# A change to a kernel

A Trainium2 kernel in raw Bass. Each change is traced through the code before it is run; then its result is given, and at the end why.

## The inputs

From the reference program:

~~~python
D_MODEL = 1024
BATCH = 1
SEQ = 256
DEPTH = 2
CTX_LEN = 256
GRID_W = 64
N_DIR = 2
N_BRANCH = 3
BRANCH_WIDTH = 512
RMS_EPS = 1e-6
NEG_INF = -1e30
RWKV_HEAD = 64
RWKV_HEADS = BRANCH_WIDTH // RWKV_HEAD
RWKV_DECAY_LORA = 64
RWKV_A_LORA = 64
RWKV_V_LORA = 32
RWKV_G_LORA = 128
RWKV_LNX_EPS = 64e-5
NA_HEAD = 64
NA_HEADS = BRANCH_WIDTH // NA_HEAD
NA_WIN_R = 8
NA_WIN_C = 16
NA_QC = 16
NA_BAND = NA_QC + NA_WIN_C
NA_NCB = GRID_W // NA_QC
MLSTM_HEADS = 4
MLSTM_DQK = 64
MLSTM_DV = BRANCH_WIDTH // MLSTM_HEADS
MLSTM_CHUNK = 64
GATE_CAP = 15.0
ROPE_ROT = MLSTM_DQK // 4
ROPE_BASE = 10000.0
N_EXPERTS = 64
TOP_K = 8
N_GROUPS = 8
TOPK_GROUPS = 4
D_EXPERT = 128
D_SHARED = 256
ROUTED_SCALE = 2.5
RWKV_COLS = 3 * BRANCH_WIDTH + N_DIR * RWKV_DECAY_LORA + N_DIR * RWKV_A_LORA + RWKV_G_LORA
NA_COLS = 3 * BRANCH_WIDTH
MLSTM_QK = MLSTM_HEADS * MLSTM_DQK
MLSTM_COLS = 2 * MLSTM_QK + 2 * BRANCH_WIDTH + 2 * N_DIR * MLSTM_HEADS
GATE_COLS = N_BRANCH * D_MODEL
~~~

The reference program's inputs, by name, type and shape:

~~~text
x: float32 [1, 256, 1024]
c: float32 [1, 1024]
ctx: float32 [1, 256, 1024]
c_ctx: float32 [1024]
w_ada: float32 [2, 1024, 6144]
b_ada: float32 [2, 6144]
norm1_g: float32 [2, 1024]
norm2_g: float32 [2, 1024]
w_in: float32 [2, 1024, 8080]
rw_mu: float32 [2, 1920]
rw_w0: float32 [2, 2, 512]
rw_w2: float32 [2, 2, 64, 512]
rw_a0: float32 [2, 2, 512]
rw_a2: float32 [2, 2, 64, 512]
rw_k_k: float32 [2, 512]
rw_k_a: float32 [2, 512]
rw_r_k: float32 [2, 8, 64]
rw_g2: float32 [2, 128, 512]
rw_lnx_g: float32 [2, 512]
rw_lnx_b: float32 [2, 512]
rw_v0: float32 [1, 512]
rw_v1: float32 [1, 512, 32]
rw_v2: float32 [1, 32, 512]
na_qn_g: float32 [2, 64]
na_kn_g: float32 [2, 64]
na_rpb: float32 [2, 8, 15, 31]
ml_i_bias: float32 [2, 2, 4]
ml_f_bias: float32 [2, 2, 4]
ml_norm_g: float32 [2, 512]
w_branch: float32 [2, 3, 512, 1024]
w_out: float32 [2, 1024, 1024]
moe_router: float32 [2, 1024, 64]
moe_bias: float32 [2, 64]
moe_w_gate: float32 [2, 64, 1024, 128]
moe_w_up: float32 [2, 64, 1024, 128]
moe_w_down: float32 [2, 64, 128, 1024]
sh_w_gate: float32 [2, 1024, 256]
sh_w_up: float32 [2, 1024, 256]
sh_w_down: float32 [2, 256, 1024]
~~~

## The kernel

This version passes the check below. Parts that the changes do not touch are left out, as marked.

~~~python
from contextlib import ExitStack
import numpy as np
import concourse.bass as bass
from concourse import mybir
F32 = mybir.dt.float32
U32 = mybir.dt.uint32
ALU = mybir.AluOpType
ACT = mybir.ActivationFunctionType
AX = mybir.AxisListType
P = 128
D = 1024
KD = D // P
SEQ = 256
# ... lines 14 to 16 left out
C = 512
KC = C // P
GRID_W = 64
HD = 64
HEADS = C // HD
L = 64
# ... lines 23 to 26 left out
E_ROUTED = 64
# ... lines 28 to 38 left out
DECAY = float(np.exp(-0.5))
LEVELS = (1, 2, 4, 8, 16, 32)
R_T, K_T, V_T, WD_T, AD_T, GD_T, GATE_T = 0, 4, 8, 12, 13, 14, 15
# ... lines 42 to 44 left out
    at = 0
# ... lines 46 to 54 left out
    at = 0
# ... lines 56 to 63 left out
def constants():
    c = np.zeros((P, NCST), np.float32)
    def put(name, a):
        at, n = CST[name]
# ... lines 68 to 70 left out
    half = np.arange(P) // HD
# ... lines 72 to 89 left out
    for d in range(2):
        lev = []
# ... lines 92 to 100 left out
    row = np.arange(P)[:, None]
# ... lines 102 to 113 left out
    def __init__(self, sem, base=0):
        self.sem = sem
# ... lines 116 to 120 left out
class Kit:
# ... lines 122 to 138 left out
    def cst(self, name, rows=P):
        at, n = CST[name]
        return self.cst_sb[0:rows, at:at + n]
    def par(self, l, name, rows=P):
        at, n = PAR[name]
        return self.par_sb[0:rows, l * NPAR + at:l * NPAR + at + n]
def stage_modulation(nc, k):
# ... lines 146 to 148 left out
    with ExitStack() as ctx:
# ... lines 150 to 153 left out
        row = ctx.enter_context(nc.sbuf_tensor("mod_row", [2, 6 * D], F32))
        ps = ctx.enter_context(nc.psum_tensor("mod_ps", [P, 2, 512], F32))
        psT = ctx.enter_context(nc.psum_tensor("modT_ps", [P, 512], F32))
        with nc.Block() as block:
# ... lines 158 to 173 left out
            def _(act):
                act.wait_ge(cst_in.sem, cst_in.at(48))
                act.activation(sg[:], cv[:], ACT.Sigmoid).then_inc(silu.sem, 1)
                for l in range(DEPTH):
                    if l:
                        act.wait_ge(turned.sem, turned.at(l))
# ... lines 180 to 185 left out
            def _(pe):
                pe.wait_ge(silu.sem, silu.at(2))
                for l in range(DEPTH):
# ... lines 189 to 202 left out
                    last.then_inc(turned.sem, 1)
            @block.vector
            def _(dve):
                dve.wait_ge(silu.sem, silu.at(1))
                dve.tensor_tensor(sv[:], sg[:], cv[:], ALU.mult).then_inc(silu.sem, 1)
                for l in range(DEPTH):
                    dve.wait_ge(turned.sem, turned.at(l + 1))
# ... lines 210 to 223 left out
def stage_norm(nc, k, l, which, x, h, t0, x_source=None):
    sq_done, sum_done, root_done, scaled, h_done, x_in = k.signals(
        "norm_sq", "norm_sum", "norm_root", "norm_scaled", "norm_h", "norm_x_in")
    N = T - t0
    shift, scale = (0, 1) if which == 1 else (3, 4)
    with ExitStack() as ctx:
        tmp = ctx.enter_context(nc.sbuf_tensor(f"norm_tmp{l}{which}", [P, KD, T], F32))
        rstd = ctx.enter_context(nc.sbuf_tensor(f"norm_rstd{l}{which}", [P, T], F32))
        ps = ctx.enter_context(nc.psum_tensor(f"norm_ps{l}{which}", [P, 512], F32))
        with nc.Block(no_gpsimd_drain=True) as block:
# ... lines 234 to 239 left out
            def _(act):
# ... lines 241 to 247 left out
                for c in range(KD):
                    act.wait_ge(scaled.sem, scaled.at(c + 1))
                    for s in range(2):
                        if s * CTX >= t0:
                            last = act.activation(h[:, c, s * CTX:(s + 1) * CTX], tmp[:, c, s * CTX:(s + 1) * CTX],
                                                  ACT.Identity,
                                                  scale=k.mod[:, l, s, scale * KD + c:scale * KD + c + 1],
# ... lines 255 to 273 left out
def stage_projection(nc, k, l, h, pr, pn, vna, vml):
# ... lines 275 to 277 left out
    with ExitStack() as ctx:
        ring = ctx.enter_context(nc.sbuf_tensor(f"win_ring{l}", [P, 2, KD, 512], F32))
        ps = ctx.enter_context(nc.psum_tensor(f"win_ps{l}", [P, 8, 512], F32))
        with nc.Block() as block:
# ... lines 282 to 319 left out
            def _(act):
                for half, dst in enumerate((pr, pn)):
                    with act.Fori(0, 2) as i:
                        for b in range(8):
                            act.wait_ge(tile_done.sem, tile_done.at(16 * half + b + 1) + i * 8)
                            act.activation(dst[:, bass.ds(i * 8 + b, 1)].rearrange("p a t -> p (a t)"), ps[:, b],
                                           ACT.Copy).then_inc(tile_out.sem, 1)
                for j, dst in enumerate((vna, vml)):
                    for tt in range(4):
                        act.wait_ge(tile_done.sem, tile_done.at(NBLK * 4 + j * 4 + tt + 1))
                        act.activation(dst[:, tt], ps[:, j * 4 + tt], ACT.Copy).then_inc(tile_out.sem, 1)
        for s, n in zip((win0, win1, tile_done, tile_out, h_saved), (80, 80, 40, 48, 16)):
            s.advance(n)
def stage_attention(nc, k, l, pn, vna):
# ... lines 334 to 342 left out
    with ExitStack() as ctx:
# ... lines 344 to 355 left out
        with nc.Block(no_gpsimd_drain=True) as block:
# ... lines 357 to 361 left out
            def _(act):
# ... lines 363 to 375 left out
                for u in range(NU + 2):
# ... lines 377 to 380 left out
                    if u >= 2:
# ... lines 382 to 385 left out
                        act.activation(pt[:, u % 2, 0:n], psT[:, u % 2, 0:n], ACT.Copy).then_inc(pt_out.sem, 1)
# ... lines 387 to 468 left out
def stage_mlstm(nc, k, l, pr, pn, vml):
# ... lines 470 to 474 left out
    with ExitStack() as ctx:
# ... lines 476 to 483 left out
        F = sb("F", [8, T])
# ... lines 485 to 497 left out
        psA = pp("psA", [P, 3, 512])
# ... lines 499 to 505 left out
        with nc.Block(no_gpsimd_drain=True) as block:
# ... lines 507 to 510 left out
            def _(act):
# ... lines 512 to 525 left out
                for u, (h, d) in enumerate(units):
# ... lines 527 to 530 left out
                    act.activation(bs[:], psB[:], ACT.Copy).then_inc(bs_done.sem, 1)
# ... lines 532 to 551 left out
            def _(dve):
# ... lines 553 to 577 left out
                dve.tensor_scalar(gc[:], g[:, 0:CTX], F[:, CTX - 1:CTX], None, ALU.add).then_inc(b_done.sem, 1)
# ... lines 579 to 620 left out
            def _(pe):
# ... lines 622 to 627 left out
                for i in range(6):
                    src = g[:, i * P:(i + 1) * P] if i < 4 else gc[:, (i - 4) * P:(i - 3) * P]
                    last = pe.transpose(psM[:, 1, i * 8:(i + 1) * 8], src, k.cst("ident", 8)[:, 0:8])
# ... lines 631 to 633 left out
                for u, (h, d) in enumerate(units):
# ... lines 635 to 639 left out
                    if d == 0:
                        for i in range(2):
                            pe.matmul(psA[:, i], pn[r:r + HD, kt, i * P:(i + 1) * P], pn[r:r + HD, qt],
                                      start=True, stop=True)
                        for i in range(2):
                            last = pe.matmul(psA[:, 2, i * SEQ:(i + 1) * SEQ],
# ... lines 646 to 650 left out
                    for ps, lhs in ((psN, lambda i: vml[:, i, h * P:(h + 1) * P]), (psD, lambda i: k.cst("ones"))):
# ... lines 652 to 659 left out
                    if d == 1:
# ... lines 661 to 663 left out
                        pe.matmul(psM[:, 0], k.cst("ones"), hd[:], start=True, stop=True).then_inc(hsum_done.sem, 1)
# ... lines 665 to 669 left out
def stage_rwkv_features(nc, k, l, pr, sg, aa, kk, ka, g):
# ... lines 671 to 674 left out
    NT = 15
# ... lines 676 to 679 left out
    with ExitStack() as ctx:
# ... lines 681 to 683 left out
        m1 = sb("m1", [P, NT])
        mh = sb("mh", [P, NT])
# ... lines 686 to 693 left out
        ps = ctx.enter_context(nc.psum_tensor(f"rf_ps{l}", [P, 4, 512], F32))
# ... lines 695 to 698 left out
        with nc.Block(no_gpsimd_drain=True) as block:
            @block.sync
            def _(sp):
# ... lines 702 to 704 left out
                else:
                    sp.wait_ge(shifted.sem, shifted.at(NT))
# ... lines 707 to 709 left out
            def _(act):
                act.wait_ge(mix_done.sem, mix_done.at(1))
                for i in range(NT):
                    act.wait_ge(sum_done.sem, sum_done.at(i + 1))
                    act.activation(pr[:, i], pr[:, i], ACT.Identity, scale=m1[:, i:i + 1]).then_inc(own_done.sem, 1)
                act.wait_ge(shifted.sem, shifted.at(NT))
                act.activation(pr[:, WD_T], pr[:, WD_T], ACT.Tanh).then_inc(act_done.sem, 1)
                act.activation(pr[:, GD_T], pr[:, GD_T], ACT.Sigmoid).then_inc(act_done.sem, 1)
                for n, (kind, d, c) in enumerate(jobs):
# ... lines 719 to 722 left out
                    elif kind == "a":
                        last = act.activation(aa[:, d, c], ps[:, n % 4], ACT.Sigmoid,
                                              bias=k.par(l, "a0")[:, d * KC + c:d * KC + c + 1])
                    elif kind == "g":
                        last = act.activation(g[:, c], ps[:, n % 4], ACT.Copy)
                    elif kind == "v1":
                        last = act.activation(low[:], ps[0:32, n % 4], ACT.Copy)
# ... lines 730 to 738 left out
            def _(dve):
# ... lines 740 to 749 left out
                for i in range(NT):
# ... lines 751 to 757 left out
                finish(NT - 1)
# ... lines 759 to 787 left out
            def _(pe):
                pe.wait_ge(w_in.sem, w_in.at(16))
                pe.wait_ge(act_done.sem, act_done.at(2))
                for n, (kind, d, c) in enumerate(jobs):
# ... lines 792 to 798 left out
                    elif kind == "g":
                        last = pe.matmul(o, g2[:, c * P:(c + 1) * P], pr[:, GD_T], start=True, stop=True)
                    elif kind == "v1":
                        for i in range(KC):
                            last = pe.matmul(ps[0:32, n % 4], v1[:, i], pr[:, V_T + i], start=i == 0, stop=i == KC - 1)
                    else:
                        if c == 0:
                            pe.wait_ge(lora_out.sem, lora_out.at(n))
                        last = pe.matmul(o, v2[:, c * P:(c + 1) * P], low[:], start=True, stop=True)
                    last.then_inc(lora_done.sem, 1)
                for c in range(KC):
                    pe.wait_ge(ksq_done.sem, ksq_done.at(c + 1))
                    if c >= 2:
                        pe.wait_ge(kroot_done.sem, kroot_done.at(c - 1))
                    pe.matmul(psK[:, c % 2], k.cst("blk"), sq[:, c % 2], start=True, stop=True
                              ).then_inc(ksum_done.sem, 1)
        for x, n in zip((w_in, mix_done, sum_done, own_done, shifted, act_done, lora_done, lora_out, vf_moved,
                         ksq_done, ksum_done, kroot_done, kk_done),
                        (16, 1, NT, NT, NT, 2, len(jobs), len(jobs), 16, KC, KC, KC, KC)):
            x.advance(n)
# ... lines 819 to 825 stand in the diff
    NCH = SEQ // L
    with ExitStack() as ctx:
        def sb(name, shape):
            return [ctx.enter_context(nc.sbuf_tensor(f"sc_{name}{l}{d}", shape, F32)) for d in range(2)]
        sgs = sb("sgs", [P, KC, L])
        F = sb("F", [P, KC, L])
        E = sb("E", [P, KC, L])
        R = sb("R", [P, KC, L])
        Z = sb("Z", [P, KC, L])
        vst = sb("vst", [P, KC, L])
        ex = sb("ex", [P, 4, KC, L])
        bb, kd, S2 = E, R, Z
        ra = [sb("ra", [P, KC, 2, L]),
              [pn[:, NK_T + d].rearrange("p (c a n) -> p c a n", c=KC, a=2) for d in range(2)]]
        hat = sb("hat", [P, KC, 3, L])
        pri = sb("pri", [P, KC, 3, L])
        M = sb("M", [P, 2, KC, P])
        at = sb("at", [P, KC, L])
        cm = [pr[:, WD_T:WD_T + 3].rearrange("p a (b c n) -> p (a b) c n", b=2, c=KC),
              ctx.enter_context(nc.sbuf_tensor(f"sc_cm{l}", [P, 6, KC, L], F32))[:]]
        N = sb("N", [P, KC, L])
        NT = sb("NT", [P, KC, L])
        XI = sb("XI", [P, KC, L])
        bk = sb("bk", [P, HEADS, L])
        uv = sb("uv", [P, HEADS, L])
        rhs = sb("rhsb", [P, KC, L])
        S = sb("S", [P, KC, L])
        wl = [sb(f"wl{b}", [P, KC]) for b in range(2)]
        ps = [ctx.enter_context(nc.psum_tensor(f"sc_ps{l}{d}", [P, 4, 512], F32)) for d in range(2)]
        def half(d, bank, i):
            return ps[d][:, bank, i * 256:(i + 1) * 256].rearrange("p (c n) -> p c n", c=KC)
        psA = [ps[d][:, 0:2].rearrange("p b (h n) -> p b h n", n=P) for d in range(2)]
        psX = [half(d, 0, 0) for d in range(2)]
        psN = [half(d, 0, 1) for d in range(2)]
        psNT = [half(d, 1, 0) for d in range(2)]
# ... lines 861 to 867 stand in the diff
        def columns(d, seg, i):
            return bass.ds(seg * SEQ + (i * L if d == 0 else (NCH - 1) * L - i * L), L)
        def w(eng, d, name, seg, i, n=1):
            s, m = sem[d][name], per_step[name]
            eng.wait_ge(s.sem, s.at(n) + (seg * NCH + i) * m)
        eye = k.cst("eye").unsqueeze(1).broadcast_to([P, KC, L])
# ... lines 874 to 909 stand in the diff
                        act.activation(uv[d][HD:P, 1:HEADS:2], psU[d][HD:P], ACT.Copy).then_inc(sem[d]["uout"].sem, 1)
                    for d in range(2):
                        w(act, d, "sy", seg, i)
# ... lines 913 to 919 stand in the diff
            def _(dve):
                for d in range(2):
                    dve.memset(S[d][:], 0.0).then_inc(sem[d]["state"].sem, 1)
                    dve.memset(k.scratch[:, d:d + 1], 0.0).then_inc(sem[d]["yout"].sem, 1)
                dve.drain()
                def cumulate(d, seg, i):
                    col = columns(d, seg, i)
                    dve.tensor_copy(sgs[d][:], sg[:, d, :, col])
                    dve.tensor_copy(vst[d][:], pr[:, V_T:V_T + KC, col])
                    dve.drain()
                    dve.tensor_tensor_scan(F[d][:].rearrange("p c n -> p (c n)"), k.cst("reset"),
                                           sgs[d][:].rearrange("p c n -> p (c n)"), 0.0, ALU.mult, ALU.add)
                    dve.drain()
                    dve.tensor_tensor(R[d][:], F[d][:, :, L - 1:L].broadcast_to([P, KC, L]), F[d][:], ALU.subtract)
                    dve.tensor_tensor(E[d][:], F[d][:], sgs[d][:], ALU.subtract)
                    dve.drain()
                    dve.tensor_tensor(Z[d][:], R[d][:], sgs[d][:], ALU.add).then_inc(sem[d]["gates"].sem, 1)
                def operands(d, seg, i):
                    col = columns(d, seg, i)
                    o_ra = ra[i % 2][d]
                    w(dve, d, "exps", seg, i)
                    dve.tensor_tensor(bb[d][:], kk[:, :, col], aa[:, d, :, col], ALU.mult)
                    dve.tensor_tensor(kd[d][:], ka[:, :, col], aa[:, d, :, col], ALU.mult)
                    dve.drain()
                    dve.tensor_tensor(kd[d][:], kd[d][:], pr[:, K_T:K_T + KC, col], ALU.add)
                    dve.tensor_tensor(o_ra[:, :, 0], pr[:, R_T:R_T + KC, col], ex[d][:, 0], ALU.mult)
                    dve.scalar_tensor_tensor(out=o_ra[:, :, 1], in0=kk[:, :, col], scalar=-1.0,
                                             in1=ex[d][:, 1], op0=ALU.mult, op1=ALU.mult)
                    dve.drain()
                    for o, e in ((hat, 2), (pri, 3)):
                        dve.tensor_tensor(o[d][:, :, 0], bb[d][:], ex[d][:, e], ALU.mult)
                        dve.tensor_tensor(o[d][:, :, 1], kd[d][:], ex[d][:, e], ALU.mult)
# ... lines 952 to 998 stand in the diff
                    for d in range(2):
                        w(dve, d, "sy", seg, i)
                        dve.tensor_tensor(S[d][:], S2[d][:], psS[d], ALU.add).then_inc(sem[d]["state"].sem, 1)
                    dve.drain()
                with dve.Fori(0, 2) as seg:
                    for d in range(2):
                        cumulate(d, seg, 0)
                    for d in range(2):
                        operands(d, seg, 0)
                    for i in range(NCH):
                        step(seg, i)
            @block.tensor
            def _(pe):
                heads = [(h, h // 2, (h % 2) * HD) for h in range(HEADS)]
                def wp(d, name, seg, i, n=1):
                    w(pe, d, name, seg, i, n)
                    pe.sem_inc(waited.sem, 1)
                def step(seg, i):
                    for d in range(2):
                        w(pe, d, "feats", seg, i)
                        for h, hp, r in heads:
                            o = h % 2
                            last = pe.matmul(psA[d][:, o, hp], hat[d][r:r + HD, hp, o:o + 2].rearrange("p a n -> p (a n)"),
                                             ra[i % 2][d][r:r + HD, hp].rearrange("p a n -> p (a n)"), start=True, stop=True)
                        last.then_inc(sem[d]["mats"].sem, 1)
# ... lines 1024 to 1044 stand in the diff
                                                 pri[d][r:r + HD, hp, o:o + 2].rearrange("p a n -> p (a n)"),
                                                 k.cst("ident")[r:r + HD, r:r + HD])
                                for h, hp, r in heads:
                                    q = HD - r
# ... lines 1049 to 1055 stand in the diff
                                if m < 5:
                                    pe.matmul(psN[d][r:r + HD, hp], NT[d][r:r + HD, hp], XI[d][r:r + HD, hp],
                                              start=True, stop=True)
                                last = pe.matmul(psNT[d][r:r + HD, hp], XI[d][r:r + HD, hp], NT[d][r:r + HD, hp],
                                                 start=True, stop=True)
                            last.then_inc(sem[d]["nn"].sem, 1)
# ... lines 1062 to 1072 stand in the diff
                        wp(d, "nout", seg, i, 5)
                        for h, hp, r in heads:
                            last = pe.matmul(psU[d][r:r + HD, hp], NT[d][r:r + HD, hp], rhs[d][r:r + HD, hp],
                                             start=True, stop=True)
                        last.then_inc(sem[d]["u"].sem, 1)
                    for d in range(2):
                        wp(d, "uout", seg, i)
                        for h, hp, r in heads:
                            pe.matmul(psS[d][r:r + HD, hp], bk[d][:, h], uv[d][:, h], start=True, stop=True)
                        for h, hp, r in heads:
                            pe.matmul(psY[d][r:r + HD, hp], S[d][r:r + HD, hp], ra[i % 2][d][r:r + HD, hp, 0],
                                      start=hp == 0, stop=False)
                        for h, hp, r in heads:
                            last = pe.matmul(psY[d][r:r + HD, hp], uv[d][:, h], M[d][:, h % 2, hp, 0:L],
                                             start=False, stop=hp == KC - 1)
                        last.then_inc(sem[d]["sy"].sem, 1)
                with pe.Fori(0, 2) as seg:
                    for i in range(NCH):
                        step(seg, i)
        for d in range(2):
            for n in names:
                sem[d][n].advance(per_step[n] * 2 * NCH + (n in ("state", "yout")))
def stage_rwkv_readout(nc, k, l, pr, aa, ka, g, y):
    (y_sum, mean_ps, cen, sq_done, var_ps, root_done, bon_in, bon_ps, out_done) = k.signals(
        "ro_ysum", "ro_mean", "ro_centred", "ro_sq", "ro_var", "ro_root", "ro_bonus_in", "ro_bonus", "ro_out")
    with ExitStack() as ctx:
# ... lines 1099 to 1102 left out
        psV = ctx.enter_context(nc.psum_tensor(f"ro_psV{l}", [P, 2, 512], F32))
        psB = ctx.enter_context(nc.psum_tensor(f"ro_psB{l}", [P, 2, 512], F32))
        with nc.Block(no_gpsimd_drain=True) as block:
# ... lines 1106 to 1138 left out
            def _(act):
                for c in range(KC):
# ... lines 1141 to 1147 left out
                    act.activation(root[:, c % 2], psV[:, c % 2], ACT.Sqrt, scale=1.0 / HD, bias=k.cst("eps")[:, 1:2]
                                   ).then_inc(root_done.sem, 1)
            @block.tensor
            def _(pe):
                for c in range(KC):
# ... lines 1153 to 1155 left out
                    pe.matmul(psM[:, c % 2], k.cst("blk"), y[:, 0, c], start=True, stop=True).then_inc(mean_ps.sem, 1)
# ... lines 1157 to 1159 left out
                    pe.matmul(psB[:, c % 2], k.cst("blk"), bon[:, c % 2], start=True, stop=True
# ... lines 1161 to 1164 left out
                    pe.matmul(psV[:, c % 2], k.cst("blk"), sq[:, c % 2], start=True, stop=True).then_inc(var_ps.sem, 1)
        for x in (y_sum, mean_ps, cen, sq_done, var_ps, root_done, bon_in, bon_ps, out_done):
            x.advance(KC)
def stage_merge(nc, k, l, pr, pn, x, h, t0, x_source):
    N = T - t0
# ... lines 1170 to 1174 left out
    with ExitStack() as ctx:
# ... lines 1176 to 1183 left out
        with nc.Block(no_gpsimd_drain=True) as block:
# ... lines 1185 to 1205 left out
            def _(pe):
                pe.wait_ge(hx_in.sem, hx_in.at(16))
                with pe.Fori(0, KD // 2) as i:
                    for j in range(2):
                        pe.wait_ge(ring_in[j].sem, ring_in[j].at(16) + i * 16)
                        pe.wait_ge(y_used.sem, y_used.at(1 + j) + i * 2)
                        for b in range(3):
                            for c in range(KD):
                                last = pe.matmul(psG[:, b, 0:N], ring[:, j, b * KD + c], h[:, c, t0:T],
                                                 start=c == 0, stop=c == KD - 1)
                            last.then_inc(g_done.sem, 1)
                        for b in range(3):
                            for c in range(KC):
                                last = pe.matmul(psY[:, b, 0:N], ring[:, j, 3 * KD + b * KC + c], branch[b](c),
# ... lines 1220 to 1223 left out
                for m in range(KD):
                    if m >= 2:
                        pe.wait_ge(x_done.sem, x_done.at(m - 1))
                    for c in range(KD):
                        last = pe.matmul(psO[:, m % 2, 0:N], wo[:, c, m * P:(m + 1) * P], mg[:, c, t0:T],
# ... lines 1229 to 1231 left out
            def _(act):
                with act.Fori(0, KD // 2) as i:
                    for j in range(2):
                        act.wait_ge(y_used.sem, y_used.at(1 + j) + i * 2)
                        for b in range(3):
                            act.wait_ge(g_done.sem, g_done.at(3 * j + b + 1) + i * 6)
                            act.activation(gate[:, b, 0:N], psG[:, b, 0:N], ACT.Sigmoid).then_inc(g_out.sem, 1)
            @block.vector
            def _(dve):
                with dve.Fori(0, KD // 2) as i:
                    for j in range(2):
                        for b in range(3):
                            dve.wait_ge(g_out.sem, g_out.at(3 * j + b + 1) + i * 6)
                            dve.wait_ge(y_done.sem, y_done.at(3 * j + b + 1) + i * 6)
                            dve.tensor_tensor(gate[:, b, 0:N], gate[:, b, 0:N], psY[:, b, 0:N], ALU.mult)
                        dve.drain()
                        dve.tensor_tensor(gate[:, 0, 0:N], gate[:, 0, 0:N], gate[:, 1, 0:N], ALU.add)
                        dve.drain()
                        dve.tensor_tensor(mg[:, bass.ds(i * 2 + j, 1), t0:T].rearrange("p a t -> p (a t)"),
                                          gate[:, 0, 0:N], gate[:, 2, 0:N], ALU.add).then_inc(merged.sem, 1)
# ... lines 1252 to 1265 left out
def stage_dispatch(nc, k, l, x, h, t0, gj, passes):
    N = T - t0
    NTT = N // P
    NE, GS = E_ROUTED, E_ROUTED // GROUPS
# ... lines 1270 to 1275 left out
    with ExitStack() as ctx:
# ... lines 1277 to 1290 left out
        gates = sb("gates", [P, NTT, NE])
        tot = sb("tot", [P, NTT])
        one = sb("one", [NE, N])
# ... lines 1294 to 1306 left out
        psR = ctx.enter_context(nc.psum_tensor(f"rt_psR{l}", [P, 512], F32))
# ... lines 1308 to 1312 left out
        with nc.Block() as block:
# ... lines 1314 to 1339 left out
            def _(pe):
# ... lines 1341 to 1373 left out
                pe.transpose(psC[0:1, 0:NE], rank[:, N - 1:N], k.cst("ident", NE)[:, 0:NE]).then_inc(place_ps.sem, 1)
# ... lines 1375 to 1384 left out
            def _(act):
                act.wait_ge(s_ps.sem, s_ps.at(1))
                act.activation(sc[:], psS, ACT.Sigmoid).then_inc(s_out.sem, 1)
                for tt in range(NTT):
                    for q in range(2):
# ... lines 1390 to 1392 left out
                        act.activation(ht[:, tt % 2, q * 4:q * 4 + 4], psH[:, q], ACT.Copy).then_inc(ht_out.sem, 1)
                for j in range(2):
                    act.wait_ge(gu_done.sem, gu_done.at(j + 1))
                    act.activation(sg[:, j, 0:N], psG[:, 0, 0:N], ACT.Sigmoid).then_inc(sig_done.sem, 1)
            @block.vector
            def _(dve):
# ... lines 1399 to 1475 left out
                for j in range(2):
# ... lines 1477 to 1479 left out
                    dve.tensor_tensor(a[:, j, 0:N], sg[:, j, 0:N], psG[:, 1, 0:N], ALU.mult).then_inc(act_done.sem, 1)
# ... lines 1481 to 1495 left out
def stage_experts(nc, k, l, t0, passes):
    N = T - t0
# ... lines 1498 to 1503 left out
    (tab_in, tok_done, ix_done, dst_done, waited, turned, xt_out, gu_done, sig_done, act_done, y_done, out0, out1,
     ready) = sg_[10:]
    with ExitStack() as ctx:
# ... lines 1507 to 1511 left out
        tok = sb("tok", [P, E_ROUTED], U32)
# ... lines 1513 to 1522 left out
        with nc.Block() as block:
# ... lines 1524 to 1528 left out
            def _(sp):
                R = loops(sp)
# ... lines 1531 to 1537 left out
            def _(pool):
                def scatter_rows(j):
                    pool.indirect_dma_start(k.d_y[0:N * TOP_K],
                                            bass.IndirectOffsetOnAxis(ap=dst[:, j:j + 1], axis=0), y[:, j], None,
                                            bounds_check=N * TOP_K - 1, oob_is_err=False).then_inc(stored[j].sem, 16)
                pool.memset(k.scratch[:, 0:1], 0.0).then_inc(y_done.sem, 4)
                pool.memset(k.scratch[:, 1:2], 0.0).then_inc(turned.sem, 4)
# ... lines 1545 to 1552 left out
                R = loops(pool)
                with pool.Fori(0, R) as r:
                    def gather(i, u):
                        pool.wait_ge(turned.sem, n_at(r, i, u) + 1)
# ... lines 1557 to 1561 left out
                        pool.indirect_dma_start(xg[:, u % 4], None, k.d_ht[0:N],
                                                bass.IndirectOffsetOnAxis(ap=ix[:, u % 4:u % 4 + 1], axis=0),
                                                bounds_check=N - 1, oob_is_err=False).then_inc(g_in[u % 4].sem, 16)
# ... lines 1565 to 1587 left out
                for j in range(2):
                    pool.wait_ge(stored[j].sem, R * (E_ROUTED // 2 * 16) + 16)
                pool.sem_inc(ready.sem, 1)
            @block.tensor
            def _(pe):
                R = loops(pe)
                with pe.Fori(0, R) as r, pe.Fori(0, NB) as i:
                    def slot_count(u):
                        return (r * (E_ROUTED // 4) + i * (UN // 4) + u // 4) * 16 + 16
                    def turn(u):
# ... lines 1598 to 1600 left out
                        last.then_inc(turned.sem, 1)
# ... lines 1602 to 1627 left out
            def _(act):
                R = loops(act)
                with act.Fori(0, R) as r, act.Fori(0, NB) as i:
                    def tokens_out(u):
                        act.wait_ge(turned.sem, n_at(r, i, u) + 5)
# ... lines 1633 to 1639 left out
                    def rows_out(u):
                        act.wait_ge(y_done.sem, n_at(r, i, u) + 5)
                        act.wait_ge(stored[u % 2].sem, (r * (E_ROUTED // 2) + i * (UN // 2) + u // 2) * 16 + 16)
                        act.activation(y[:, u % 2, 0:512], psY[:, 0], ACT.Copy).then_inc(out0.sem, 1)
# ... lines 1644 to 1652 left out
            def _(dve):
                R = loops(dve)
                with dve.Fori(0, R) as r:
                    dve.wait_ge(tab_in.sem, r * 16 + 16)
                    dve.tensor_scalar(tok[:], tab[:], 3, None, ALU.logical_shift_right).then_inc(tok_done.sem, 1)
# ... lines 1658 to 1673 left out
def stage_combine(nc, k, l, x, t0, gj):
    N = T - t0
    NTT = N // P
# ... lines 1677 to 1679 left out
    summed, turned, x_done, out_done = k.signals("cb_summed", "cb_turned", "cb_x", "cb_out")
    with ExitStack() as ctx:
        yg = ctx.enter_context(nc.sbuf_tensor(f"cb_yg{l}", [P, SL, PER, D], F32))
        acc = ctx.enter_context(nc.sbuf_tensor(f"cb_acc{l}", [P, 2, D], F32))
        ps = ctx.enter_context(nc.psum_tensor(f"cb_ps{l}", [P, 2, KD, P], F32))
        d_y = k.d_y.rearrange("(t p g j) n -> t g p j n", p=P, g=TOP_K // PER, j=PER)
        with nc.Block() as block:
# ... lines 1687 to 1699 left out
            def _(dve):
                def residual(tt):
                    dve.wait_ge(turned.sem, turned.at(tt + 1))
# ... lines 1703 to 1728 left out
            def _(pe):
                for tt in range(NTT):
# ... lines 1731 to 1735 left out
                    last.then_inc(turned.sem, 1)
# ... lines 1737 to 1740 left out
def hybrid_backbone_kernel(nc, d):
# ... lines 1742 to 1751 left out
    with ExitStack() as top:
# ... lines 1753 to 1760 left out
        for l in range(DEPTH):
            t0 = 0 if l < DEPTH - 1 else CTX
            x_source = k.d_xin if l == 0 else k.d_x
            with ExitStack() as lay:
                pr = lay.enter_context(nc.sbuf_tensor(f"pr{l}", [P, 16, T], F32))
# ... lines 1766 to 1796 left out
            NTT = (T - t0) // P
# ... lines 1798 to 1808 left out
def layout(i):
# ... lines 1810 to 1822 left out
    r, kk, v, lora, nq, nk_, nv, mq, mk, mv, mo, gates = [w[:, :, o[j]:o[j + 1]] for j in range(12)]
# ... lines 1824 to 1853 left out
    row, col = t // GRID_W, t % GRID_W
# ... lines 1855 to 1886 left out
~~~

## The check

Each version is built for the chip and then run in the instruction-level simulator with its race detector on. The run must end, and the outputs must be finite and agree with the reference within bounds. A version can fail by a data race, a semaphore race, a deadlock, NaN or inf, wrong values, a read of memory that it has not written, or a refusal by the build. The simulator fills memory that was never written with NaN and refuses most reads of bytes that still belong to an earlier tile.

## Change 1, to the kernel above

~~~diff
--- before.py
+++ after.py
@@ -819,7 +819,7 @@
 def stage_rwkv_scan(nc, k, l, pr, pn, sg, aa, kk, ka, y):
     names = ("gates", "exps", "feats", "mats", "turned", "masked", "parts", "tok", "cmask", "x", "xi", "nn", "nout",
              "rhs", "rhsout", "u", "uout", "sy", "yout", "state")
-    per_step = dict(gates=1, exps=1, feats=1, mats=1, turned=1, masked=1, parts=1, tok=1, cmask=2, x=6, xi=6, nn=5,
+    per_step = dict(gates=1, exps=1, feats=1, mats=1, turned=1, masked=1, parts=1, tok=1, cmask=3, x=6, xi=6, nn=5,
                     nout=5, rhs=1, rhsout=1, u=1, uout=1, sy=1, yout=1, state=1)
     sem = [dict(zip(names, k.signals(*[f"scan{d}_{n}" for n in names]))) for d in range(2)]
     (waited,) = k.signals("scan_waited", fresh=True)
@@ -861,7 +861,6 @@
         psR = [half(d, 3, 1) for d in range(2)]
         psBK = [[half(d, 2 + o, 0) for o in range(2)] for d in range(2)]
         psV = [[half(d, 2 + o, 1) for o in range(2)] for d in range(2)]
-        psAV = [half(d, 2, 1) for d in range(2)]
         psU = [half(d, 2, 0) for d in range(2)]
         psS = [half(d, 2, 1) for d in range(2)]
         psY = [half(d, 3, 0) for d in range(2)]
@@ -874,36 +873,36 @@
         with nc.Block(no_gpsimd_drain=True) as block:
             @block.scalar
             def _(act):
-                def exponentials(seg, i):
-                    for d in range(2):
-                        w(act, d, "gates", seg, i)
-                        incl, excl, prime = (F, E, R) if d == 0 else (Z, R, E)
-                        act.activation(wl[i % 2][d][:], F[d][:, :, L - 1], ACT.Exp, scale=-DECAY)
-                        act.activation(ex[d][:, 0], incl[d][:], ACT.Exp, scale=-DECAY)
-                        act.activation(ex[d][:, 1], excl[d][:], ACT.Exp, scale=-DECAY)
-                        act.activation(ex[d][:, 2], incl[d][:], ACT.Exp, scale=DECAY)
-                        act.activation(ex[d][:, 3], prime[d][:], ACT.Exp, scale=-DECAY).then_inc(sem[d]["exps"].sem, 1)
+                def exponentials(d, seg, i):
+                    w(act, d, "gates", seg, i)
+                    incl, excl, prime = (F, E, R) if d == 0 else (Z, R, E)
+                    act.activation(wl[i % 2][d][:], F[d][:, :, L - 1], ACT.Exp, scale=-DECAY)
+                    act.activation(ex[d][:, 0], incl[d][:], ACT.Exp, scale=-DECAY)
+                    act.activation(ex[d][:, 1], excl[d][:], ACT.Exp, scale=-DECAY)
+                    act.activation(ex[d][:, 2], incl[d][:], ACT.Exp, scale=DECAY)
+                    act.activation(ex[d][:, 3], prime[d][:], ACT.Exp, scale=-DECAY).then_inc(sem[d]["exps"].sem, 1)
                 def step(seg, i):
                     for d in range(2):
                         w(act, d, "masked", seg, i)
                         act.activation(at[d][0:HD], M[d][0:HD, 0, :, L:P], ACT.Copy)
                         act.activation(at[d][HD:P], M[d][HD:P, 1, :, L:P], ACT.Copy
                                        ).then_inc(sem[d]["parts"].sem, 1)
-                    for d in range(2):
-                        w(act, d, "turned", seg, i)
-                        act.activation(bk[d][:, 0:HEADS:2], psBK[d][0], ACT.Copy)
-                        act.activation(bk[d][:, 1:HEADS:2], psBK[d][1], ACT.Copy)
-                        act.activation(uv[d][HD:P, 0:HEADS:2], psV[d][0][HD:P], ACT.Copy)
-                        act.activation(uv[d][0:HD, 1:HEADS:2], psV[d][1][0:HD], ACT.Copy
-                                       ).then_inc(sem[d]["tok"].sem, 1)
                     for m in range(1, 6):
                         for d in range(2):
                             w(act, d, "nn", seg, i, m)
                             if m < 5:
                                 act.activation(N[d][:], psN[d], ACT.Copy)
                             act.activation(NT[d][:], psNT[d], ACT.Copy).then_inc(sem[d]["nout"].sem, 1)
-                        if m == 1 and i + 1 < NCH:
-                            exponentials(seg, i + 1)
+                        if m == 1:
+                            for d in range(2):
+                                w(act, d, "turned", seg, i)
+                                act.activation(bk[d][:, 0:HEADS:2], psBK[d][0], ACT.Copy)
+                                act.activation(bk[d][:, 1:HEADS:2], psBK[d][1], ACT.Copy)
+                                act.activation(uv[d][HD:P, 0:HEADS:2], psV[d][0][HD:P], ACT.Copy)
+                                act.activation(uv[d][0:HD, 1:HEADS:2], psV[d][1][0:HD], ACT.Copy
+                                               ).then_inc(sem[d]["tok"].sem, 1)
+                        if m <= 2 and i + 1 < NCH:
+                            exponentials(m - 1, seg, i + 1)
                     for d in range(2):
                         w(act, d, "u", seg, i)
                         act.activation(uv[d][0:HD, 0:HEADS:2], psU[d][0:HD], ACT.Copy)
@@ -913,7 +912,8 @@
                         act.activation(y[:, d, :, columns(d, seg, i)], psY[d], ACT.Copy
                                        ).then_inc(sem[d]["yout"].sem, 1)
                 with act.Fori(0, 2) as seg:
-                    exponentials(seg, 0)
+                    for d in range(2):
+                        exponentials(d, seg, 0)
                     for i in range(NCH):
                         step(seg, i)
             @block.vector
@@ -952,47 +952,51 @@
                         last = dve.tensor_tensor(o[d][HD:P, :, 2], bb[d][HD:P], ex[d][HD:P, e], ALU.mult)
                     last.then_inc(sem[d]["feats"].sem, 1)
                 def step(seg, i):
+                    def levels(d, first, end):
+                        lev = k.cst(f"lev{d}").rearrange("p (m n) -> p m n", m=6)[:, first:end]
+                        return dve.tensor_tensor(cm[d][:, first:end],
+                                                 at[d][:].unsqueeze(1).broadcast_to([P, end - first, KC, L]),
+                                                 lev.unsqueeze(2).broadcast_to([P, end - first, KC, L]), ALU.mult)
+                    def correct(d, m):
+                        w(dve, d, "x", seg, i, m + 1)
+                        if m == 0:
+                            dve.tensor_tensor(N[d][:], psR[d], eye, ALU.add).then_inc(sem[d]["xi"].sem, 1)
+                        else:
+                            dve.tensor_tensor(XI[d][:], psX[d], eye, ALU.add).then_inc(sem[d]["xi"].sem, 1)
                     for d in range(2):
                         w(dve, d, "mats", seg, i)
+                        lev = k.cst(f"lev{d}").rearrange("p (m n) -> p m n", m=6)[:, 0:1]
+                        for o in range(2):
+                            r = o * HD
+                            dve.tensor_tensor(cm[d][r:r + HD, 0], psA[d][r:r + HD, o, :, L:P],
+                                              lev[r:r + HD].broadcast_to([HD, KC, L]), ALU.mult)
+                        dve.drain()
+                        dve.tensor_tensor(NT[d][:], cm[d][:, 0], eye, ALU.add).then_inc(sem[d]["cmask"].sem, 1)
+                    for d in range(2):
                         for o in range(2):
                             last = dve.tensor_tensor(M[d][:, o], psA[d][:, o],
                                                      k.cst(f"mra{d}").unsqueeze(1).broadcast_to([P, KC, P]), ALU.mult)
                         last.then_inc(sem[d]["masked"].sem, 1)
-                    def levels(d, first, end):
-                        lev = k.cst(f"lev{d}").rearrange("p (m n) -> p m n", m=6)
-                        for m in range(first, end):
-                            last = dve.tensor_tensor(cm[d][:, m], at[d][:],
-                                                     lev[:, m].unsqueeze(1).broadcast_to([P, KC, L]), ALU.mult)
-                        return last
-                    def correct(d, m):
-                        w(dve, d, "x", seg, i, m + 1)
-                        dve.tensor_tensor(N[d][:] if m == 0 else XI[d][:], psX[d], eye, ALU.add
-                                          ).then_inc(sem[d]["xi"].sem, 1)
                     for d in range(2):
+                        correct(d, 0)
                         w(dve, d, "parts", seg, i)
-                        levels(d, 0, 1)
-                        dve.drain()
-                        dve.tensor_tensor(NT[d][:], cm[d][:, 0], eye, ALU.add).then_inc(sem[d]["cmask"].sem, 1)
-                        if d == 0:
-                            levels(0, 1, 6).then_inc(sem[0]["cmask"].sem, 1)
-                    correct(0, 0)
-                    levels(1, 1, 6).then_inc(sem[1]["cmask"].sem, 1)
-                    correct(1, 0)
+                        levels(d, 1, 2).then_inc(sem[d]["cmask"].sem, 1)
+                    for d in range(2):
+                        correct(d, 1)
+                        levels(d, 2, 6).then_inc(sem[d]["cmask"].sem, 1)
                     for m in range(1, 6):
                         for d in range(2):
-                            correct(d, m)
+                            if m > 1:
+                                correct(d, m)
                         if i + 1 < NCH:
-                            if m == 1:
-                                for d in range(2):
-                                    w(dve, d, "turned", seg, i)
-                                    cumulate(d, seg, i + 1)
-                            elif m in (2, 3):
-                                operands(m - 2, seg, i + 1)
+                            if m <= 2:
+                                w(dve, m - 1, "turned", seg, i)
+                                cumulate(m - 1, seg, i + 1)
+                            elif m <= 4:
+                                operands(m - 3, seg, i + 1)
                     for d in range(2):
                         w(dve, d, "rhs", seg, i)
-                        dve.tensor_copy(rhs[d][:], psR[d])
-                        dve.drain()
-                        dve.tensor_tensor(rhs[d][:], rhs[d][:], psAV[d], ALU.add).then_inc(sem[d]["rhsout"].sem, 1)
+                        dve.tensor_copy(rhs[d][:], psR[d]).then_inc(sem[d]["rhsout"].sem, 1)
                         dve.tensor_tensor(S2[d][:], S[d][:], wl[i % 2][d][:].unsqueeze(2).broadcast_to([P, KC, L]),
                                           ALU.mult)
                     dve.drain()
@@ -1024,21 +1028,25 @@
                     for m in range(6):
                         for d in range(2):
                             if m == 0:
+                                wp(d, "yout", seg, i)
                                 wp(d, "cmask", seg, i)
                             elif m > 1:
                                 wp(d, "nout", seg, i, m - 1)
+                                if m == 2:
+                                    wp(d, "cmask", seg, i, 3)
                             else:
                                 wp(d, "xi", seg, i, 1)
                                 wp(d, "cmask", seg, i, 2)
                             for h, hp, r in heads:
-                                last = pe.matmul(psX[d][r:r + HD, hp], cm[d][r:r + HD, m, hp],
+                                last = pe.matmul((psX if m else psR)[d][r:r + HD, hp], cm[d][r:r + HD, m, hp],
                                                  N[d][r:r + HD, hp] if m else k.cst("eye")[r:r + HD],
                                                  start=True, stop=True)
                             last.then_inc(sem[d]["x"].sem, 1)
                         if m == 0:
+                            continue
+                        if m == 1:
                             for d in range(2):
                                 wp(d, "state", seg, i)
-                                wp(d, "yout", seg, i)
                                 for h, hp, r in heads:
                                     o = h % 2
                                     pe.transpose(psBK[d][o][:, hp],
@@ -1049,7 +1057,6 @@
                                     last = pe.matmul(psV[d][h % 2][q:q + HD, hp], vst[d][r:r + HD, hp],
                                                      k.cst("ident")[r:r + HD, r:r + HD], start=True, stop=True)
                                 last.then_inc(sem[d]["turned"].sem, 1)
-                            continue
                         for d in range(2):
                             wp(d, "xi", seg, i, m + 1)
                             for h, hp, r in heads:
@@ -1062,11 +1069,12 @@
                     for d in range(2):
                         wp(d, "tok", seg, i)
                         for h, hp, r in heads:
+                            pe.matmul(psR[d][r:r + HD, hp], ra[i % 2][d][r:r + HD, hp, 1], S[d][r:r + HD, hp],
+                                      start=hp == 0, stop=False)
+                        for h, hp, r in heads:
                             q = HD - r
-                            pe.matmul(psR[d][r:r + HD, hp], ra[i % 2][d][r:r + HD, hp, 1], S[d][r:r + HD, hp],
-                                      start=True, stop=True)
-                            last = pe.matmul(psAV[d][r:r + HD, hp], M[d][q:q + HD, h % 2, hp, L:P], uv[d][q:q + HD, h],
-                                             start=True, stop=True)
+                            last = pe.matmul(psR[d][r:r + HD, hp], M[d][q:q + HD, h % 2, hp, L:P], uv[d][q:q + HD, h],
+                                             start=False, stop=hp == KC - 1)
                         last.then_inc(sem[d]["rhs"].sem, 1)
                     for d in range(2):
                         wp(d, "rhsout", seg, i)
~~~

### Trace

1. The diff, hunk by hunk.
 - `per_step`: `cmask` goes from 2 to 3.
 - `psAV` is removed (bank 2, half 1).
 - ACT: `exponentials` takes `d`. The `turned`/`tok` copies move to after `nout` 1. `exponentials(m - 1, ...)` runs at m=1 and m=2. The prologue loops over `d`.
 - DVE: `cm[d][:, 0]` comes straight from `psA` times level 0. `NT` is built before `M`. `levels` is one instruction with 3 free dims. `correct(d, 0)` reads `psR`. `cumulate` runs at m=1,2 and `operands` at m=3,4. `rhs` is a single copy.
 - PE: the m=0 product goes to `psR` (bank 3, half 1) after `yout`. The transposes move to m=1. `cmask` 3 is waited at m=2. The rhs phase accumulates two products in `psR`.

2. Counts per step and direction.
 - `cmask` is raised by the `NT` add, by `levels(d, 1, 2)` and by `levels(d, 2, 6)`: 3. PE waits for 1, 2 and 3. At the second step the `w` targets are 4, 5 and 6, and the last step (number 7) ends at 24, which matches the advance of 3*2*4.
 - `xi` is raised by `correct` 0 and 1 outside the loop and 2..5 inside: 6. `x` is raised 6 times and `exps` once. All agree with `per_step`.

3. Can the new order deadlock? Step i=0 by hand.
 - DVE waits `mats` d0, raises `cmask` 1, does the same for d1, then raises `masked` for both. PE m=0 needs `yout` 1 (the initial memset supplies it) and `cmask` 1, and raises `x` 1.
 - DVE `correct(0,0)` proceeds. `parts` needs only `masked`. `cmask` 2 follows and PE m=1 runs. `correct(d,1)` gets `x` 2 and raises `xi` 2.
 - PE passes `state` (initial 1), transposes, raises `turned`, then raises `nn` 1.
 - ACT raises `nout` 1 for both directions, then `tok`, then waits for `gates` of d0 at i+1. DVE at m=1 gives that after `turned` alone.
 - At m=2 DVE needs `x` 3, hence `nout` 1, already given, and `cmask` 3, raised before the loop. ACT then waits for `gates` d1, which DVE supplies after `correct(d,2)`.
 - At m=3 `x` 4 needs `nout` 2, which ACT raised before `exponentials(1)`. `operands(0)` then finds `exps` d0, and m=4 finds d1. At i=3 neither engine prefetches. No cycle.

4. Does PE overwrite `psA` (banks 0 and 1) while DVE still masks it? m=0 now writes bank 3. The first write into bank 0 is m=1, after `wp(d, "xi", seg, i, 1)`. That increment stands behind both `M` products in DVE's order. `psNT` in bank 1 comes later still. Closed.

5. Bank 3 before m=0. The earlier `psY` is read by ACT before `yout`; target step+1 includes the initial memset, so it names the previous step's copy. The earlier `psR` read ended at `rhsout`, and the `psBK[1]`/`psV[1]` reads ended at `tok`. PE waited for all of them. The transposes at m=1 write banks 2 and 3 after `xi` 1 of both directions, so `correct(d,0)` has finished with `psR`. Bank 2 was last read as `psS`, and `wp(d, "state", ...)` covers it. The moved wait still precedes the first bank-2 write.

6. Does the direct `cm` product give the old value? Before, it was `at` times level 0, with `at` equal to `psA` times `mra`. Rows 0:HD at o=0 and HD:P at o=1 are the same rows that `at` takes. Equality needs `mra` to be one wherever level 0 is nonzero. The constants' lines are left out, so this cannot be closed by value; the code's level decomposition of one strictly masked matrix is consistent with it. Shapes: `[64, 4, 64]` for output, PSUM input and the broadcast `[64, 1, 64]`. Only one input is in PSUM.

7. Is the wide `levels` legal? For `levels(d, 2, 6)` the output is `[P, 4, 4, 64]`, contiguous. `at` has steps 0, 64, 1 and `lev` has steps 64, 0, 1: three free dims. The Trainium skill page on DVE operands gives this instruction three 3-D patterns, and the SBUF page keeps the partition count apart from the step pairs, so three free dims fit. `cm[0]` is 3 tiles of 512, or 6 levels of 256. Writes to levels 2..5 leave levels 0 and 1 untouched.

8. Data lifetimes.
 - `vst` and `pri` are read by the transposes. `w(dve, m - 1, "turned", ...)` precedes `cumulate(m - 1)`, and `operands` for that direction comes two trips later.
 - `ex` is rewritten by ACT after `gates` for i+1, which DVE raised after its earlier reads.
 - `wl` alternates on `i % 2`. `at` is rewritten after the next `masked`, behind the last `levels` read.
 - `uv` and `bk` are rewritten after `turned`, and their last PE reads ended at the previous `sy`, which ACT waited for.
 - `N` and `XI` are rewritten only after `x` of the current step.
 - DVE: `cm` level 0 is drained before `NT` reads it. `rhs` has no DVE reader, so its drain may go.

9. Accumulation in `psR`. The first loop uses `start=hp == 0`. Heads 0 and 1 clear bank 3's bits on partitions 0-63 and 64-127. Heads 2..7 find clear bits and overwrite. The second loop then adds in all columns. No other write to bank 3 stands between, and `psY` starts only after `rhsout`. The sum equals the old copy plus add, with no extra rounding of note. DVE reads after `rhs`, on the last matmul. Values close.

10. Which row tiles write there? In the first loop head 6 reads rows 0-63 and writes partitions 0-63 of bank 3. In the second, head 0 has q=64, so it reads rows 64-127 and also writes partitions 0-63 of bank 3. Head 7 and head 1 mirror this. No wait stands between the loops. The Trainium skill's PSUM page says two TensorE writes from different row tiles into one bank and quadrant can collide on the chip. The old code put the crossed product in bank 2. `psY` mixes 64-row and 128-row operands, a different case. This is a real hardware hazard. The check, however, is the simulator with its race detector; both writes sit on one engine in program order, and the skill says matmuls start and complete in that order. Whether the simulator models row-tile overlap is not stated. This stays open.

11. Weighing. Counts, order, lifetimes and accumulation bits close. The riskiest new access is the crossed product into `psR`: its values close by `start=hp == 0` in a complete first loop, while its row-tile overlap remains the one route to a bank-conflict report. The unseen `mra`/`lev` values are a smaller risk. The forecast is a pass, with moderate confidence.

Verdict before the run: it passes the check (chance of passing: 64 in 100).

### Result

The version failed with a data race.

~~~text
PsumBankConflict: PSUM bank conflict (core 0): PE WRITE(sc_ps00) and the earlier PE WRITE(sc_ps00) both use PSUM bank 3, partitions 0-31, and nothing orders them: the earlier instruction is PE instruction #1269 and engine PE is only synchronized with PE instructions through #1246. PSUM collision: two Tensor Engine matmuls from different row tiles (stationary operands at SBUF partitions 0 and 64, tiling mode 64x64) write the same PSUM bank quadrant (partitions 0-63 and 0-63) without ordering. The PE array runs different row tiles of one tiling mode concurrently; on trn2 this is NRT error 1004 (PSUM_COLLISION) at 4 or more fp32 columns per matmul and silently wrong sums at 1-2 columns.
Prior Instruction I-4539 :  PE Matmult out=[dt.float32@sc_ps00_set+1984:[[2048, 64], [1, 64]]] in=[dt.float32@sc_S00_set+192:[[256, 64], [1, 64]], dt.float32@sc_ra00_set+448:[[512, 64], [1, 64]]] start_tensor_calc=False stop_tensor_calc=False tile_size=(64, 64) tile_position=(0, 0) 
Current Instruction I-4541 :  PE Matmult out=[dt.float32@sc_ps00_set+1792:[[2048, 64], [1, 64]]] in=[dt.float32@sc_uv00_set+32768:[[512, 64], [1, 64]], dt.float32@sc_M00_set+65600:[[1024, 64], [1, 64]]] start_tensor_calc=False stop_tensor_calc=False tile_size=(64, 64) tile_position=(64, 0) 
~~~

## Trying a fix

Trace step 10 found this fault. I-4539 is head 6's `ra`/`S` product at `tile_position=(0, 0)`, and I-4541 is head 0's `M`/`uv` product at (64, 0). Both write bank 3 of `sc_ps00`, and PE's last synchronisation reaches only #1246, before #1269. The repair needs a completion wait between the loops.

~~~diff
--- before.py
+++ after.py
@@ -821,5 +821,5 @@
              "rhs", "rhsout", "u", "uout", "sy", "yout", "state")
     per_step = dict(gates=1, exps=1, feats=1, mats=1, turned=1, masked=1, parts=1, tok=1, cmask=3, x=6, xi=6, nn=5,
-                    nout=5, rhs=1, rhsout=1, u=1, uout=1, sy=1, yout=1, state=1)
+                    nout=5, rhs=2, rhsout=1, u=1, uout=1, sy=1, yout=1, state=1)
     sem = [dict(zip(names, k.signals(*[f"scan{d}_{n}" for n in names]))) for d in range(2)]
     (waited,) = k.signals("scan_waited", fresh=True)
@@ -996,5 +996,5 @@
                                 operands(m - 3, seg, i + 1)
                     for d in range(2):
-                        w(dve, d, "rhs", seg, i)
+                        w(dve, d, "rhs", seg, i, 2)
                         dve.tensor_copy(rhs[d][:], psR[d]).then_inc(sem[d]["rhsout"].sem, 1)
                         dve.tensor_tensor(S2[d][:], S[d][:], wl[i % 2][d][:].unsqueeze(2).broadcast_to([P, KC, L]),
@@ -1070,6 +1070,8 @@
                         wp(d, "tok", seg, i)
                         for h, hp, r in heads:
-                            pe.matmul(psR[d][r:r + HD, hp], ra[i % 2][d][r:r + HD, hp, 1], S[d][r:r + HD, hp],
-                                      start=hp == 0, stop=False)
+                            last = pe.matmul(psR[d][r:r + HD, hp], ra[i % 2][d][r:r + HD, hp, 1], S[d][r:r + HD, hp],
+                                             start=hp == 0, stop=False)
+                        last.then_inc(sem[d]["rhs"].sem, 1)
+                        wp(d, "rhs", seg, i)
                         for h, hp, r in heads:
                             q = HD - r
~~~

The increment sits on head 7's straight product, the last of eight, so PE's wait covers all of them before a crossed product starts. `rhs` now rises twice per step: PE waits for the first, DVE for the second, and `advance` follows `per_step` to 16. The later increments follow PE's wait in program order, and the next step's follow `rhsout`, so no count is ambiguous. The accumulation bits are untouched. A fault that this one hid is the main remaining risk. Chance of passing: 85 in 100.

The patched version passed the check.

The pass bears out the cause and the ordering: PE's wait for the first `rhs` increment cures the fault, though the patched version was not run on a chip. The accumulation in `psR`, the dropped `psAV` and the single `rhs` copy all stay. Given up is any overlap of a direction's crossed products with its straight ones. One run tested the three edits together, so it proves none alone.

## Why change 1 failed

Step 10 located the pair rightly. The rule that decides it is on the Trainium skill's PSUM page: row tiles of one mode run concurrently, and software must order their writes to one bank and quadrant. Columns that differ do not help.

Before the change the crossed product went to `psAV` in bank 2, so each bank and quadrant in this phase had one row tile. A chip would be harmed: the page measured error 1004 from 4 fp32 columns, and each write here has 64.

The trace in hindsight. Step 10 found the very hazard and then set it aside: "both writes sit on one engine in program order". That sentence is true, but it is no answer to a hazard that the step had just called real; the step left the case open. The PSUM page says software must synchronize exactly these writes, so program order could not close the case. The printed `q = HD - r`, the shared `psR` target and the lack of any `wp` between the loops were sufficient.

Step 9's "Values close" covered only the accumulation bits; it held only if the writes did not collide. Step 11 then named the overlap as the one route to a bank-conflict report and still forecast a pass. Step 10 was right that the simulator's coverage of row-tile overlap is not stated. That gap gave no ground for expecting a pass once the hazard had been found real.

The first run stopped here and said nothing of later faults. The patched version keeps the rest of the change and passes, which supports the count, deadlock and lifetime steps, with `rhs` now counted twice per step.

To carry over. When matmuls that use only part of the array's rows write one PSUM bank, whether or not they accumulate, compare the stationary start partition of each against the bank and output quadrant. If different row tiles of one tiling mode meet there with no wait between them, PE program order does not make it safe.
